# A change to a kernel

A Trainium2 kernel in raw Bass. Each change is traced through the code before it is run; then its result is given, and at the end why.

## The inputs

From the reference program:

~~~python
D_MODEL = 1024
BATCH = 1
SEQ = 2048
DEPTH = 2
DEC_BATCH = 8
DEC_SEQ = 4
PAST_LEN = 16384
PAGE_SIZE = 128
N_EVEN = (DEPTH + 1) // 2
N_ODD = DEPTH // 2
RWKV_HEAD = 64
RWKV_W = D_MODEL // 2
RWKV_HEADS = RWKV_W // RWKV_HEAD
RWKV_W_LORA = 64
RWKV_A_LORA = 64
RWKV_PROJ = 3 * RWKV_W + RWKV_W_LORA + RWKV_A_LORA
RWKV_GN_EPS = 64e-5
GLA_VW = D_MODEL // 2
GLA_KW = GLA_VW // 2
GLA_HEADS = 4
GLA_DK = GLA_KW // GLA_HEADS
GLA_DV = GLA_VW // GLA_HEADS
GLA_LORA = 16
GLA_GATE_NORM = 16.0
GLA_CHUNK = 64
GLA_PROJ = 2 * GLA_KW + GLA_VW + GLA_LORA
EVEN_WIDTH = RWKV_W + GLA_VW
EVEN_PROJ = RWKV_PROJ + GLA_PROJ + EVEN_WIDTH
CONV_C = D_MODEL
CONV_W = 31
ODD_PROJ = 3 * CONV_C
RMS_EPS = 1e-6
LN_EPS = 1e-5
kernel_name = 'hybrid_rwkv7_gla_conformer_conv_step'
_drawn_inputs = setup_inputs
def setup_inputs(seed: int = 0) -> dict:
    key = jax.random.key(seed)
    ks = iter(jax.random.split(key, 40))
    nrm = lambda shape, s: s * jax.random.normal(next(ks), shape, jnp.float32)
    E, O = N_EVEN, N_ODD
    return {
        'x_prompt': nrm((BATCH, SEQ, D_MODEL), 1.0),
        'x_sample': nrm((DEC_BATCH, DEC_SEQ, D_MODEL), 1.0),
        'state_rwkv_shift': nrm((E, DEC_BATCH, RWKV_PROJ), 1.0),
        'state_rwkv': nrm((E, DEC_BATCH, RWKV_HEADS, RWKV_HEAD, RWKV_HEAD), 0.3),
        'state_gla': nrm((E, DEC_BATCH, GLA_HEADS, GLA_DK, GLA_DV), 0.3),
        'cache_conv': nrm((O, DEC_BATCH, CONV_W - 1, CONV_C), 0.5),
        'norm_even': 1.0 + nrm((E, D_MODEL), 0.05),
        'w_in_even': nrm((E, D_MODEL, EVEN_PROJ), D_MODEL ** -0.5),
        'rwkv_mu': jax.random.uniform(next(ks), (E, RWKV_PROJ), jnp.float32),
        'rwkv_w0': nrm((E, RWKV_W), 0.5),
        'rwkv_w_up': nrm((E, RWKV_W_LORA, RWKV_W), RWKV_W_LORA ** -0.5),
        'rwkv_a0': nrm((E, RWKV_W), 0.1),
        'rwkv_a_up': nrm((E, RWKV_A_LORA, RWKV_W), RWKV_A_LORA ** -0.5),
        'rwkv_k_k': 0.85 + nrm((E, RWKV_W), 0.05),
        'rwkv_k_a': 1.0 + nrm((E, RWKV_W), 0.05),
        'rwkv_r_k': nrm((E, RWKV_HEADS, RWKV_HEAD), 0.1),
        'rwkv_ln_w': 1.0 + nrm((E, RWKV_W), 0.05),
        'rwkv_ln_b': nrm((E, RWKV_W), 0.02),
        'gla_g_up': nrm((E, GLA_LORA, GLA_KW), GLA_LORA ** -0.5),
        'gla_g_b': nrm((E, GLA_KW), 0.1),
        'gla_norm': 1.0 + nrm((E, GLA_DV), 0.05),
        'w_out_even': nrm((E, EVEN_WIDTH, D_MODEL), EVEN_WIDTH ** -0.5),
        'norm_odd': 1.0 + nrm((O, D_MODEL), 0.05),
        'w_in_odd': nrm((O, D_MODEL, ODD_PROJ), D_MODEL ** -0.5),
        'b_in_odd': nrm((O, ODD_PROJ), 0.02),
        'conv_w': nrm((O, CONV_W, CONV_C), CONV_W ** -0.5),
        'conv_b': nrm((O, CONV_C), 0.02),
        'conv_ln_w': 1.0 + nrm((O, CONV_C), 0.05),
        'conv_ln_b': nrm((O, CONV_C), 0.02),
        'w_out_odd': nrm((O, CONV_C, D_MODEL), CONV_C ** -0.5),
        'final_norm': 1.0 + nrm((D_MODEL,), 0.05),
    }
def setup_inputs(seed=0):
    import zlib
    import numpy as np
    out = dict(_drawn_inputs(seed))
    spreads = {}
    factors = {'rwkv_k_k': 5.23,
     'rwkv_ln_w': 2.949,
     'rwkv_ln_b': 7.581,
     'gla_norm': 2.932,
     'conv_b': 4.74,
     'conv_ln_w': 3.469,
     'conv_ln_b': 8.0}
    for name, (base, spread) in spreads.items():
        noise = np.random.default_rng([zlib.crc32(name.encode()), seed]).standard_normal(out[name].shape)
        drawn = base * np.exp(spread * noise) if base else spread * noise
        out[name] = __import__('jax').numpy.asarray(drawn.astype(out[name].dtype))
    for name, factor in factors.items():
        out[name] = (out[name] * factor).astype(out[name].dtype)
    return out
~~~

## The kernel

This version passes the check below. Parts that the changes do not touch are left out, as marked.

~~~python
from contextlib import ExitStack
import math
import numpy as np
import concourse.bass as bass
from concourse import mybir
F32 = mybir.dt.float32
ACT = mybir.ActivationFunctionType
ALU = mybir.AluOpType
P = 128
D = 1024
KT = D // P
SEQ = 2048
SB, SL = 8, 4
NS = SB * SL
T = SEQ + NS
BLK = 512
NB = SEQ // BLK
C = 64
NC = BLK // C
RB = 416
NRB = T // RB
# ... lines 22 to 25 left out
CW = 31
HALO = CW - 1
# ... lines 28 to 43 left out
def build(nc, A):
    ctx = ExitStack()
    with ctx:
        def sb(name, *shape):
            return ctx.enter_context(nc.sbuf_tensor(name, list(shape), F32))
# ... lines 49 to 53 left out
        ps = [ctx.enter_context(nc.psum_tensor(f"bank{i}", [P, 512], F32)) for i in range(8)]
        PJ, EB, Q = ps[0:2], ps[2:4], ps[4:8]
# ... lines 56 to 61 left out
        H = hctx.enter_context(nc.sbuf_tensor("H", [P, KT, T], F32))
# ... lines 63 to 65 left out
        ident, ident2, bones, ones = cst("ident"), cst("ident2"), cst("bones"), cst("ones")
        eps = cst("eps")
        s_ssum = sem("square_sums_ready")
        s_proj = sem("projection_ready")
# ... lines 70 to 82 left out
        s_var = sem("variance_ready")
        a_sq = sem("squares_done")
# ... lines 85 to 96 left out
        v_h = sem("normalised_done")
        v_mix = sem("mixed")
        v_cs = sem("log_decay_summed")
        v_cl = sem("key_sums_clamped")
        v_kn = sem("key_normalised")
# ... lines 102 to 113 left out
        v_o = sem("gated")
# ... lines 115 to 124 left out
        p_u = sem("glu_done")
        p_ys = sem("channel_sum_done")
        v_acc = sem("taps_added")
        s_tap = sem("tensor_taps_added")
        a_dg = sem("tap_diagonals_done")
        v_pr = sem("sample_products_done")
# ... lines 131 to 133 left out
        d_x = [sem("x_loaded0"), sem("x_loaded1")]
        d_w = sem("weights_loaded")
        d_p = sem("parameters_loaded")
        d_s = sem("states_loaded")
        d_o = sem("outputs_stored")
        d_o2 = sem("state_stored")
        d_r = sem("residual_loaded")
        d_g = sem("gate_loaded")
        d_sg = [sem("gate_stored0"), sem("gate_stored1")]
        def norm_stage():
            with nc.sbuf_tensor("xin", [P, KT, RB], F32) as xin, \
                    nc.sbuf_tensor("xsq", [P, KT, RB], F32) as xsq, \
                    nc.sbuf_tensor("rst", [P, RB], F32) as rst, \
                    nc.sbuf_tensor("gn", [P, KT], F32) as gn:
# ... lines 148 to 154 left out
                with nc.Fori(0, NRB) as b:
                    with nc.Block() as block:
                        @block.sync
                        def _(sp):
                            sp.dma_start(xin[:], A["xT"][:, :, bass.ds(b * RB, RB)]).then_inc(d_x[0], 16)
                        @block.scalar
                        def _(act):
                            act.wait_ge(d_x[0], 16)
                            nc.scalar.activation(xsq[:], xin[:], ACT.Square).then_inc(a_sq, 1)
                            act.wait_ge(s_ssum, 1)
                            nc.scalar.activation(rst[:], EB[0][:, 0:RB], ACT.Ln, scale=1.0 / D,
                                                 bias=eps[:, E_RMS:E_RMS + 1]).then_inc(a_ln, 1)
                            act.wait_ge(a_ln, 1)
# ... lines 168 to 181 stand in the diff
                                    H[:, k, bass.ds(b * RB, RB)], xin[:, k, :], gn[:, k:k + 1],
                                    rst[:], ALU.mult, ALU.mult)
                    rounds_end()
        def project(bank, w, t, cols, n, m=P):
            for k in range(KT):
# ... lines 187 to 192 stand in the diff
            with c1:
                def sb(name, *shape):
                    return c1.enter_context(nc.sbuf_tensor(name, list(shape), F32))
                W = sb("W", P, 4, D)
                LT = sb("LT", P, T)
                par = sb("rpar", P, 10)
                omm = sb("romm", P, 4)
                LU = sb("LU", P, P)
                raw = [sb(f"raw{i}", P, 1 + BLK) for i in range(3)]
                raws = [sb(f"raws{i}", P, SB, SL + 1) for i in range(3)]
# ... lines 203 to 217 left out
                r, k, v = sb("r", P, BLK), sb("k", P, BLK), sb("v", P, BLK)
                t0, t1, t2 = sb("t0", P, BLK), sb("t1", P, BLK), sb("t2", P, BLK)
                sg, aa, cs = sb("sg", P, BLK), sb("aa", P, BLK), sb("cs", P, BLK)
                eb, enb, ebm = sb("eb", P, BLK), sb("enb", P, BLK), sb("ebm", P, BLK)
                kkn, kp = sb("kkn", P, BLK), sb("kp", P, BLK)
                bv = [sb(f"bv{i}", P, BLK) for i in range(3)]
                gs = [sb(f"gs{i}", P, BLK) for i in range(3)]
                ebC = [sb(f"ebC{i}", P, SB) for i in range(2)]
                ysb = [sb(f"ysb{i}", P, BLK) for i in range(2)]
                yc, rs = sb("yc", P, BLK), sb("rs", P, BLK)
                with nc.Block() as block:
# ... lines 229 to 232 left out
                    tmp = [t2, sg]
                    @block.sync
                    def _(sp):
                        sp.dma_start(W[:, 0, :], A["w_even"][0]).then_inc(d_w, 16)
                        sp.dma_start(muL, A["mu_lora"]).then_inc(d_p, 16)
                        sp.dma_start(stg, A["shift_in"][12]).then_inc(d_p, 16)
                        sp.wait_ge(p_sh, 2)
                        sp.dma_start(A["shift_out"][12], shl).then_inc(d_o, 16)
                        sp.wait_ge(d_o, 16)
                    @block.gpsimd
                    def _(pool):
                        for z in [*ZR[2:], BKs, VSs, VS, S, BK]:
                            nc.gpsimd.memset(z[:], 0.0)
                        pool.wait_ge(d_p, 32)
                        nc.gpsimd.tensor_copy(rawL[:, :, 0:1].squeeze(2), stg).then_inc(p_set, 1)
                        pool.wait_ge(a_ev, NB + 1)
                        nc.gpsimd.tensor_copy(shl[:, 0:1], LR[:, SEQ - 1:SEQ]).then_inc(p_sh, 1)
                        pool.wait_ge(d_p, 32)
                        nc.gpsimd.tensor_copy(shl[:, 1:1 + SB], rawL[:, :, SL:SL + 1].squeeze(2)).then_inc(p_sh, 1)
                    @block.tensor
                    def _(pe):
                        pe.wait_ge(d_w, 16)
                        for b, (c0, n) in enumerate(COLS):
                            if b >= 2:
                                pe.wait_ge(a_ev, b - 1)
                            project(PJ[b % 2], W, 0, c0, n).then_inc(s_proj, 1)
                    @block.scalar
                    def _(act):
                        for b, (c0, n) in enumerate(COLS):
                            act.wait_ge(s_proj, b + 1)
                            if b < NB:
                                out, src = LR[:, c0:c0 + n], PJ[b % 2][:, 0:n]
                            else:
                                act.wait_ge(d_p, 32)
# ... lines 267 to 326 left out
        def rwkv_step(u, step, W, LT, par, omm, LU, raw, raws, shr, shi, ZRb, BKb, VSb, M, BT, UV, XX, T1, WV, W0, S,
# ... lines 328 to 336 left out
            if e is not None:
                c0, n = COLS[e]
# ... lines 339 to 824 left out
        def gla_stage():
            c1 = ExitStack()
            with c1:
                def sb(name, *shape):
                    return c1.enter_context(nc.sbuf_tensor(name, list(shape), F32))
                B = {
# ... lines 831 to 843 left out
                W, GD = B["W"], B["GD"]
# ... lines 845 to 871 left out
        def gla_step(u, step, B):
            W, GD, par, GL, Sh, Sg, AT, KT_, VT, VM = (B[x] for x in ("W", "GD", "par", "GL", "Sh", "Sg", "AT", "KT", "VT", "VM"))
            q, k, x, la, cs, eb, enb, o, sq, rs = (B[y] for y in ("q", "k", "x", "la", "cs", "eb", "enb", "o", "sq", "rs"))
# ... lines 875 to 878 left out
            if e is not None:
                c0, n = COLS[e]
# ... lines 881 to 893 left out
            with nc.Block() as block:
# ... lines 895 to 991 left out
                def _(act):
# ... lines 993 to 1024 left out
                    if c is not None:
                        for h in range(2):
                            act.wait_ge(s_Y, h + 1)
                            if g is not None:
                                act.wait_ge(v_o, 2 * h + 1)
                            nc.scalar.activation(o[h][:, 0:cn], (Q[3], Q[0])[h][:, 0:cn], ACT.Copy).then_inc(a_y, 1)
                    if e is not None:
                        for h in range(2):
                            evacuate(4 + h, gse[h][:, 0:n], ACT.Silu)
                @block.vector
                def _(dve):
                    if e is not None:
                        dve.wait_ge(s_lora, 1)
                        if step == 0:
                            dve.wait_ge(d_p, 32)
                        nc.vector.tensor_scalar(x[:, 0:n], EB[0][:, 0:n], par[:, G_GB:G_GB + 1], None, ALU.add).then_inc(v_g, 1)
# ... lines 1041 to 1048 left out
                    if e is not None:
# ... lines 1050 to 1053 left out
                        nc.vector.tensor_tensor_scan(cs[:, 0:n], rm, x[:, 0:n], 0.0, ALU.mult, ALU.add).then_inc(v_cs, 1)
                    if c is not None and not sample_c:
# ... lines 1056 to 1061 left out
                        for j in range(NC):
                            dve.wait_ge(v_S, 1 + 2 * j)
                            nc.vector.tensor_tensor(Sh[:, j + 1, :], Q[1 + j % 2][:, (j // 2) * P:(j // 2 + 1) * P], Sh[:, j, :],
                                                    ALU.add).then_inc(v_S, 1)
                            dve.wait_ge(v_S, 2 + 2 * j)
                            nc.vector.tensor_scalar(Sh[:, j + 1, :], Sh[:, j + 1, :], ec[:, j:j + 1], None, ALU.mult).then_inc(v_S, 1)
                    if sample_c:
# ... lines 1069 to 1075 left out
                        for i in range(2):
                            nc.vector.tensor_tensor(Sg[:, 4 * i:4 * i + 4, :], Q[1 + i].rearrange("p (s v) -> p s v", v=P),
                                                    Sg[:, 4 * i:4 * i + 4, :], ALU.add).then_inc(v_x1, 1)
# ... lines 1079 to 1081 left out
                    if g is not None:
                        for h in range(2):
                            dve.wait_ge(a_rs, h + 1)
                            nc.vector.tensor_tensor(rs[h][:, 0:m], o[h][:, 0:m], rs[h][:, 0:m], ALU.mult).then_inc(v_o, 1)
                            dve.wait_ge(v_o, 2 * h + 1)
                            nc.vector.scalar_tensor_tensor(rs[h][:, 0:m], rs[h][:, 0:m], par[:, G_NORM:G_NORM + 1],
                                                           B["gs"][g % 3][h][:, 0:m], ALU.mult, ALU.mult).then_inc(v_o, 1)
# ... lines 1089 to 1091 left out
                        nc.vector.tensor_tensor(QGe[:, 0:n], q[:, 0:n], eb[:, 0:n], ALU.mult).then_inc(v_zr, 1)
                        nc.vector.tensor_tensor(KGe[:, 0:n], k[:, 0:n], enb[:, 0:n], ALU.mult).then_inc(v_zr, 1)
                @block.gpsimd
                def _(pool):
                    if e is not None:
                        pool.wait_ge(a_exp, 1)
                        last = eb[:, 0:n].rearrange("p (s j) -> p s j", j=SL if sample_e else C)[:, :, -1:].squeeze(2)
                        nc.gpsimd.tensor_copy(B["ebC"][e % 2][:, :], last).then_inc(p_e, 1)
# ... lines 1100 to 1113 stand in the diff
                        load_o(sp, 0)
                        sp.dma_start(WO[:], A["w_out_even"]).then_inc(d_w, 16)
                        sp.dma_start(gno[:], A["norm_odd"]).then_inc(d_p, 16)
                        for s_, v_ in ((d_x[0], 16), (d_x[1], 16), (d_w, 16), (d_p, 16)):
                            sp.wait_ge(s_, v_)
                rounds_end()
                for step in range(NRB + 1):
                    e = step if step < NRB else None
                    g = step - 1 if step else None
# ... lines 1123 to 1164 stand in the diff
                                act.wait_ge(a_ln, 1)
                                nc.scalar.activation(rs2[:], rs2[:], ACT.Exp, scale=-0.5).then_inc(a_rs, 1)
                        @block.vector
# ... lines 1168 to 1184 stand in the diff
                    rounds_end()
        LAST_PE_TAPS = 13
        def conv_stage():
            c1 = ExitStack()
            with c1:
                def sb(name, *shape):
                    return c1.enter_context(nc.sbuf_tensor(name, list(shape), F32))
                B = {
                    "W": [sb(f"oW{i}", P, 3, D) for i in range(2)], "par": [sb(f"opar{i}", P, 4) for i in range(2)],
# ... lines 1194 to 1201 stand in the diff
                    one = (lambda a: a[t:t + 1]) if static else (lambda a: a[bass.ds(t, 1)])
                    sp.dma_start(B["W"][i][:], one(A["w_odd"]).rearrange("c j p n -> p (c j) n")).then_inc(d_w, 16)
                    sp.dma_start(B["par"][i][:], one(A["odd_par"]).rearrange("c p n -> p (c n)")).then_inc(d_p, 16)
                    sp.dma_start(B["cw"][i][:], one(A["conv_w"]).rearrange("c p n -> p (c n)")).then_inc(d_p, 16)
                with nc.Block() as block:
                    @block.sync
                    def _(sp):
                        load(sp, 0, 0, True)
                        sp.wait_ge(d_w, 16)
                        sp.wait_ge(d_p, 32)
                    @block.gpsimd
                    def _(pool):
                        nc.gpsimd.memset(ysum[:], 0.0)
                        for i in range(2):
                            nc.gpsimd.memset(B["U"][i][:, 0:HALO], 0.0)
# ... lines 1217 to 1221 left out
                    conv_step(B, j * 2 + 3, j * 2 + 2, j * 2 + 1, 1, False)
                conv_step(B, None, CT - 1, CT - 2, 0, True)
                conv_step(B, None, None, CT - 1, 1, True)
        def conv_step(B, e, c, g, i, static):
            W, par, U, Us = B["W"][i], B["par"][i], B["U"][i], B["Us"][i]
            U2, Us2, cw2, par2 = B["U"][1 - i], B["Us"][1 - i], B["cw"][1 - i], B["par"][1 - i]
            acc, accg, sg, va, gt, dg, pr = B["acc"][1 - i], B["acc"][i], B["sg"], B["va"], B["gt"], B["dg"], B["pr"]
# ... lines 1229 to 1234 stand in the diff
            last_e = e is not None and static and e == CT - 1
            with nc.Block() as block:
                @block.sync
                def _(sp):
                    if e is not None:
                        sp.dma_start(Us[:, :, 0:HALO], one(A["conv_in"], e).rearrange("c p s j -> p (c s) j")).then_inc(d_s, 16)
                    if g is not None:
                        sp.dma_start(one(A["Y"], g).rearrange("c p n -> p (c n)"), accg[:]).then_inc(d_o2, 16)
                    if e is not None and not last_e:
                        sp.dma_start(B["W"][1 - i][:], one(A["w_odd"], e + 1).rearrange("c j p n -> p (c j) n")).then_inc(d_w, 16)
                        if c is not None:
                            sp.wait_ge(v_acc, nv)
                            sp.wait_ge(v_smp, 1)
                        sp.dma_start(B["par"][1 - i][:], one(A["odd_par"], e + 1).rearrange("c p n -> p (c n)")).then_inc(d_p, 16)
                        sp.dma_start(B["cw"][1 - i][:], one(A["conv_w"], e + 1).rearrange("c p n -> p (c n)")).then_inc(d_p, 16)
                        sp.wait_ge(d_w, 16)
                        sp.wait_ge(d_p, 32)
# ... lines 1252 to 1277 stand in the diff
                        for d in range(npe):
# ... lines 1279 to 1285 stand in the diff
                            if b >= 2:
                                if t < 2:
                                    act.wait_ge(p_u, b - 1)
                                else:
                                    act.wait_ge(d_sg[b % 2], 16 * (b // 2))
                            nc.scalar.activation(dst[b % 2][:, 0:n], RING[x % NR][:, 0:n], func, bias=par[:, t:t + 1]).then_inc(a_ev, 1)
                        act.wait_ge(a_ev, 3 * b + 3)
# ... lines 1293 to 1311 stand in the diff
                def _(dve):
                    if c is None:
                        return
                    for j in range(SL):
                        nc.vector.tensor_tensor(pr[:, :, j * SB:(j + 1) * SB], Us2[:, :, j:j + CW].rearrange("p s d -> p d s"),
                                                cw2[:, :].unsqueeze(2).to_broadcast([P, CW, SB]), ALU.mult).then_inc(v_pr, 1)
                    dve.wait_ge(v_pr, SL)
                    nc.vector.tensor_reduce(accs.rearrange("p (s j) -> p j s", j=SL),
                                            pr[:, :, :].rearrange("p d (j s) -> p j s d", s=SB), mybir.AxisListType.X,
                                            ALU.add).then_inc(v_pr, 1)
                    dve.wait_ge(v_pr, SL + 1)
                    nc.vector.tensor_scalar(accs, accs, par2[:, O_CB:O_CB + 1], None, ALU.add).then_inc(v_smp, 1)
                    for d in range(npe, CW):
                        out, src, w = acc[:, 0:SEQ], U2[:, d:d + SEQ], cw2[:, d:d + 1]
                        if d == npe:
                            nc.vector.tensor_scalar(out, src, w, par2[:, O_CB:O_CB + 1], ALU.mult, ALU.add).then_inc(v_acc, 1)
                        else:
                            dve.wait_ge(v_acc, d - npe)
                            nc.vector.scalar_tensor_tensor(out, src, w, out, ALU.mult, ALU.add).then_inc(v_acc, 1)
                    dve.wait_ge(v_acc, nv)
                    for b in range(NB if npe else 0):
                        dve.wait_ge(s_tap, b + 1)
                        out = acc[:, b * BLK:(b + 1) * BLK]
                        nc.vector.tensor_tensor(out, out, Q[b][:, :], ALU.add).then_inc(v_sum, 1)
            rounds_end()
        def final_stage():
            c1 = ExitStack()
            with c1:
# ... lines 1340 to 1409 stand in the diff
                                act.wait_ge(a_ln, 1)
                                nc.scalar.activation(rsf[:], rsf[:], ACT.Exp, scale=-0.5).then_inc(a_rs, 1)
# ... lines 1412 to 1418 stand in the diff
                                act.wait_ge(a_ln, n0 + 1)
# ... lines 1420 to 1462 stand in the diff
        gla_stage()
        even_out_stage()
        conv_stage()
        hctx.close()
        final_stage()
def constants():
    K = np.zeros((P, NCONST), np.float32)
# ... lines 1470 to 1473 left out
    live = (s < NS) & (t < NS) & (s // SL == t // SL)
# ... lines 1475 to 1483 left out
    put("ones", 1.0)
    put("reset", (np.arange(BLK) % C != 0)[None, :])
    put("resets", (np.arange(NS) % SL != 0)[None, :])
    put("seq", (s < NS) & (s // SL == np.arange(SB)[None, :]))
    put("maskG", (r // C == c // C) & (r <= c))
    put("maskGs", (r < NS) & (c < NS) & (r // SL == c // SL) & (r <= c))
# ... lines 1490 to 1493 left out
def kernel(**inputs):
# ... lines 1495 to 1499 left out
    def col(x):
        return x.reshape(-1, P).T
    def pad_row(x):
        return np.concatenate([x, np.zeros_like(x[:1])], 0)
    x = np.concatenate([I["x_prompt"].reshape(SEQ, D), I["x_sample"].reshape(NS, D)], 0)
# ... lines 1505 to 1521 left out
    w_odd = np.stack([np.stack([tiles(wo[:, j * D + c * P:j * D + (c + 1) * P]) for j in range(3)]) for c in range(CT)])
    b3 = I["b_in_odd"][0].reshape(3, CT, P)
    arrays = {
        "const": constants(),
        "xT": x.T.reshape(KT, P, T).transpose(1, 0, 2),
# ... lines 1527 to 1531 left out
        "shift_in": np.stack([shift[:, a:a + P].T for a in order]),
# ... lines 1533 to 1544 left out
        "w_out_odd": tiles(I["w_out_odd"][0]),
# ... lines 1546 to 1554 left out
    A = {}
    for name, a in arrays.items():
        arrays[name] = a = np.ascontiguousarray(a)
        A[name] = nc.dram_tensor("in_" + name, a.shape, F32, kind="ExternalInput").ap()
    for name, shape in outs.items():
        A[name] = nc.dram_tensor("out_" + name, shape, F32, kind="ExternalOutput").ap()
    for name, shape in scratch.items():
        A[name] = nc.dram_tensor("tmp_" + name, shape, F32, kind="Internal").ap()
# ... lines 1563 to 1577 left out
~~~

## The check

Each version is built for the chip and then run in the instruction-level simulator with its race detector on. The run must end, and the outputs must be finite and agree with the reference within bounds. A version can fail by a data race, a semaphore race, a deadlock, NaN or inf, wrong values, a read of memory that it has not written, or a refusal by the build. The simulator fills memory that was never written with NaN and refuses most reads of bytes that still belong to an earlier tile.

## Change 1, to the kernel above

~~~diff
--- before.py
+++ after.py
@@ -168,14 +168,12 @@
                             nc.scalar.activation(rst[:], rst[:], ACT.Exp, scale=-0.5).then_inc(a_rs, 1)
                         @block.tensor
                         def _(pe):
-                            pe.wait_ge(a_sq, 1)
-                            for k in range(KT):
-                                mm = nc.tensor.matmul(EB[0][:, 0:RB], ones, xsq[:, k, :],
-                                                      start=(k == 0), stop=(k == KT - 1))
-                            mm.then_inc(s_ssum, 1)
+                            pe.wait_ge(v_cl, 1)
+                            nc.tensor.matmul(EB[0][:, 0:RB], ones, xsq[:, 0, :], start=True, stop=True).then_inc(s_ssum, 1)
                         @block.vector
                         def _(dve):
                             dve.wait_ge(d_x[0], 16)
+                            sum_tiles(dve, xsq, 1, v_pr, v_cl)
                             dve.wait_ge(a_rs, 1)
                             for k in range(KT):
                                 nc.vector.scalar_tensor_tensor(
@@ -187,6 +185,16 @@
                 mm = nc.tensor.matmul(bank[0:m, 0:n], w[:, t, k * P:k * P + m], H[:, k, cols:cols + n],
                                       start=(k == 0), stop=(k == KT - 1))
             return mm
+        def sum_tiles(dve, x, squares, halved, done, before=0):
+            dve.wait_ge(a_sq, squares)
+            w = KT // 2
+            while w > 1:
+                nc.vector.tensor_tensor(x[:, 0:w, :], x[:, 0:w, :], x[:, w:2 * w, :], ALU.add).then_inc(halved, 1)
+                before += 1
+                dve.wait_ge(halved, before)
+                w //= 2
+            nc.vector.tensor_tensor(x[:, 0, :], x[:, 0, :], x[:, 1, :], ALU.add).then_inc(done, 1)
+            return before
         COLS = [(b * BLK, BLK) for b in range(NB)] + [(SEQ, NS)]
         def rwkv_stage():
             c1 = ExitStack()
@@ -1100,14 +1108,17 @@
             rounds_end()
         BANKS = [*Q, *PJ]
         def even_out_stage():
-            with nc.sbuf_tensor("WO", [P, KT, D], F32) as WO, nc.sbuf_tensor("ob0", [P, KT, RB], F32) as ob0, \
-                    nc.sbuf_tensor("ob1", [P, KT, RB], F32) as ob1, nc.sbuf_tensor("xr0", [P, KT, RB], F32) as xr0, \
-                    nc.sbuf_tensor("xr1", [P, KT, RB], F32) as xr1, nc.sbuf_tensor("gno", [P, KT], F32) as gno, \
-                    nc.sbuf_tensor("rs2", [P, RB], F32) as rs2:
-                ob, xr = (ob0, ob1), (xr0, xr1)
+            c1 = ExitStack()
+            with c1:
+                def sb(name, *shape):
+                    return c1.enter_context(nc.sbuf_tensor(name, list(shape), F32))
+                WO = sb("WO", P, KT, D)
+                ob = [sb(f"ob{i}", P, KT, RB) for i in range(3)]
+                xr = [sb(f"xr{i}", P, KT, RB) for i in range(3)]
+                gno, rs2 = sb("gno", P, KT), sb("rs2", P, RB)
                 def load_o(sp, b):
-                    sp.dma_start(ob[b % 2][:], A["O"][:, :, b * RB:(b + 1) * RB].rearrange("k p n -> p k n")).then_inc(d_x[0], 16)
-                    sp.dma_start(xr[b % 2][:], A["xT"][:, :, b * RB:(b + 1) * RB]).then_inc(d_x[1], 16)
+                    sp.dma_start(ob[b % 3][:], A["O"][:, :, b * RB:(b + 1) * RB].rearrange("k p n -> p k n")).then_inc(d_x[0], 16)
+                    sp.dma_start(xr[b % 3][:], A["xT"][:, :, b * RB:(b + 1) * RB]).then_inc(d_x[1], 16)
                 with nc.Block() as block:
                     @block.sync
                     def _(sp):
@@ -1123,42 +1134,35 @@
                     with nc.Block() as block:
                         @block.sync
                         def _(sp):
+                            if step + 1 < NRB:
+                                load_o(sp, step + 1)
                             if g is not None:
-                                sp.dma_start(A["X2"][:, :, g * RB:(g + 1) * RB], xr[g % 2][:]).then_inc(d_o, 16)
+                                sp.dma_start(A["X2"][:, :, g * RB:(g + 1) * RB], xr[g % 3][:]).then_inc(d_o, 16)
                             if step + 1 < NRB:
-                                b = step + 1
-                                if g is not None:
-                                    sp.wait_ge(d_o, 16)
-                                    sp.wait_ge(s_ssum, 1)
-                                    sp.wait_ge(v_h, 1)
-                                load_o(sp, b)
                                 sp.wait_ge(d_x[0], 16)
                                 sp.wait_ge(d_x[1], 16)
                             if g is not None:
                                 sp.wait_ge(d_o, 16)
+                        def total(pe):
+                            pe.wait_ge(v_cl, 1)
+                            nc.tensor.matmul(EB[0][:, 0:RB], ones, ob[g % 3][:, 0, :], start=True, stop=True).then_inc(s_ssum, 1)
                         @block.tensor
                         def _(pe):
-                            if e is not None:
-                                for t in range(KT):
-                                    if t >= len(BANKS):
-                                        pe.wait_ge(v_mix, t - len(BANKS) + 1)
-                                    for k in range(KT):
-                                        mm = nc.tensor.matmul(BANKS[t % len(BANKS)][:, 0:RB], WO[:, k, t * P:(t + 1) * P],
-                                                              ob[e % 2][:, k, :], start=(k == 0), stop=(k == KT - 1))
-                                    mm.then_inc(s_proj, 1)
-                                    if t == 1 and g is not None:
-                                        sums(pe)
-                            elif g is not None:
-                                sums(pe)
-                        def sums(pe):
-                            pe.wait_ge(a_sq, 1)
-                            for k in range(KT):
-                                mm = nc.tensor.matmul(EB[0][:, 0:RB], ones, ob[g % 2][:, k, :], start=(k == 0), stop=(k == KT - 1))
-                            mm.then_inc(s_ssum, 1)
+                            for t in range(KT if e is not None else 0):
+                                if t >= len(BANKS):
+                                    pe.wait_ge(v_mix, t - len(BANKS) + 1)
+                                for k in range(KT):
+                                    mm = nc.tensor.matmul(BANKS[t % len(BANKS)][:, 0:RB], WO[:, k, t * P:(t + 1) * P],
+                                                          ob[e % 3][:, k, :], start=(k == 0), stop=(k == KT - 1))
+                                mm.then_inc(s_proj, 1)
+                                if t == 1 and g is not None:
+                                    total(pe)
+                            if e is None:
+                                total(pe)
                         @block.scalar
                         def _(act):
                             if g is not None:
-                                nc.scalar.activation(ob[g % 2][:], xr[g % 2][:], ACT.Square).then_inc(a_sq, 1)
+                                nc.scalar.activation(ob[g % 3][:], xr[g % 3][:], ACT.Square).then_inc(a_sq, 1)
                                 act.wait_ge(s_ssum, 1)
                                 nc.scalar.activation(rs2[:], EB[0][:, 0:RB], ACT.Ln, scale=1.0 / D,
                                                      bias=eps[:, E_RMS:E_RMS + 1]).then_inc(a_ln, 1)
@@ -1168,17 +1172,18 @@
                         def _(dve):
                             def add(t):
                                 dve.wait_ge(s_proj, t + 1)
-                                nc.vector.tensor_tensor(xr[e % 2][:, t, :], BANKS[t % len(BANKS)][:, 0:RB], xr[e % 2][:, t, :],
+                                nc.vector.tensor_tensor(xr[e % 3][:, t, :], BANKS[t % len(BANKS)][:, 0:RB], xr[e % 3][:, t, :],
                                                         ALU.add).then_inc(v_mix, 1)
+                            if g is not None:
+                                sum_tiles(dve, ob[g % 3], 1, v_pr, v_cl)
                             if e is not None:
                                 for t in range(2):
                                     add(t)
                             if g is not None:
                                 dve.wait_ge(a_rs, 1)
                                 for k in range(KT):
-                                    ins = nc.vector.scalar_tensor_tensor(H[:, k, g * RB:(g + 1) * RB], xr[g % 2][:, k, :], gno[:, k:k + 1],
-                                                                         rs2[:], ALU.mult, ALU.mult)
-                                ins.then_inc(v_h, 1)
+                                    nc.vector.scalar_tensor_tensor(H[:, k, g * RB:(g + 1) * RB], xr[g % 3][:, k, :], gno[:, k:k + 1],
+                                                                   rs2[:], ALU.mult, ALU.mult)
                             if e is not None:
                                 for t in range(2, KT):
                                     add(t)
@@ -1194,8 +1199,8 @@
                     "cw": [sb(f"cw{i}", P, CW) for i in range(2)],
                     "U": [sb(f"U{i}", P, HALO + SEQ) for i in range(2)],
                     "Us": [sb(f"Us{i}", P, SB, HALO + SL) for i in range(2)],
-                    "acc": [sb(f"acc{i}", P, T) for i in range(2)], "sg": [sb(f"osg{i}", P, BLK) for i in range(2)],
-                    "va": [sb(f"ova{i}", P, BLK) for i in range(2)], "gt": [sb(f"ogt{i}", P, BLK) for i in range(2)],
+                    "acc": [sb(f"acc{i}", P, T) for i in range(2)], "sg": [sb(f"osg{i}", P, RB) for i in range(2)],
+                    "va": [sb(f"ova{i}", P, RB) for i in range(2)], "gt": [sb(f"ogt{i}", P, RB) for i in range(2)],
                     "dg": sb("dg", P, LAST_PE_TAPS, P), "pr": sb("prs", P, CW, NS),
                 }
                 def load(sp, t, i, static):
@@ -1229,6 +1234,8 @@
             one = (lambda a, t: a[t:t + 1]) if static else (lambda a, t: a[bass.ds(t, 1)])
             accs = acc[:, SEQ:T]
             RING = [*PJ, *EB]
+            BLOCKS = [(b * RB, RB) for b in range(NRB)]
+            TAIL = SEQ - (NRB - 1) * RB
             NR = len(RING)
             npe = 0 if e is not None else LAST_PE_TAPS
             nv = CW - npe
@@ -1252,26 +1259,26 @@
                     if g is not None:
                         sp.wait_ge(d_o2, 16)
                     if e is not None:
-                        sp.wait_ge(p_u, NB + 1)
+                        sp.wait_ge(p_u, NRB + 1)
                         sp.dma_start(one(A["conv_p_out"], e).rearrange("c p n -> p (c n)"), U[:, SEQ:SEQ + HALO]).then_inc(d_x[0], 16)
                         sp.dma_start(one(A["conv_s_out"], e).rearrange("c p s j -> p (c s) j"), Us[:, :, SL:SL + HALO]).then_inc(d_x[0], 16)
                         sp.wait_ge(d_x[0], 32)
                 @block.tensor
                 def _(pe):
-                    for b, (c0, n) in enumerate(COLS):
+                    for b, (c0, n) in enumerate(BLOCKS):
                         if e is not None:
                             for t in range(3):
                                 x = 3 * b + t
                                 if x >= NR:
                                     pe.wait_ge(a_ev, x - NR + 1)
                                 project(RING[x % NR], W, t, c0, n).then_inc(s_proj, 1)
-                        if npe and c is not None and b < NB:
-                            if b == 0:
-                                pe.wait_ge(a_dg, npe)
-                            for d in range(npe):
-                                mm = nc.tensor.matmul(Q[b][:, :], dg[:, d, :], U2[:, d + c0:d + c0 + BLK],
-                                                      start=(d == 0), stop=(d == npe - 1))
-                            mm.then_inc(s_tap, 1)
+                    for b in range(NB if npe else 0):
+                        if b == 0:
+                            pe.wait_ge(a_dg, npe)
+                        for d in range(npe):
+                            mm = nc.tensor.matmul(Q[b][:, :], dg[:, d, :], U2[:, d + b * BLK:d + (b + 1) * BLK],
+                                                  start=(d == 0), stop=(d == npe - 1))
+                        mm.then_inc(s_tap, 1)
                 @block.scalar
                 def _(act):
                     if c is not None:
@@ -1279,7 +1286,7 @@
                             nc.scalar.activation(dg[:, d, :], ident, ACT.Copy, scale=cw2[:, d:d + 1]).then_inc(a_dg, 1)
                     if e is None:
                         return
-                    for b, (c0, n) in enumerate(COLS):
+                    for b, (c0, n) in enumerate(BLOCKS):
                         for t, (dst, func) in enumerate(((va, ACT.Identity), (sg, ACT.Sigmoid), (gt, ACT.Silu))):
                             x = 3 * b + t
                             act.wait_ge(s_proj, x + 1)
@@ -1293,19 +1300,18 @@
                         act.dma_start(one(A["SG"], e)[:, :, c0:c0 + n].rearrange("c p n -> p (c n)"),
                                       gt[b % 2][:, 0:n]).then_inc(d_sg[b % 2], 16)
                     for i_ in range(2):
-                        act.wait_ge(d_sg[i_], 16 * len(range(i_, NB + 1, 2)))
+                        act.wait_ge(d_sg[i_], 16 * len(range(i_, NRB, 2)))
                 @block.gpsimd
                 def _(pool):
                     if e is not None:
-                        for b, (c0, n) in enumerate(COLS):
+                        for b, (c0, n) in enumerate(BLOCKS):
                             pool.wait_ge(a_ev, 3 * b + 2)
-                            if b < NB:
-                                nc.gpsimd.tensor_tensor(U[:, HALO + c0:HALO + c0 + n], va[b % 2][:, 0:n], sg[b % 2][:, 0:n],
-                                                        ALU.mult).then_inc(p_u, 1)
-                            else:
-                                pool.wait_ge(d_s, 16)
-                                nc.gpsimd.tensor_tensor(Us[:, :, HALO:HALO + SL], va[b % 2][:, 0:n].rearrange("p (s j) -> p s j", j=SL),
-                                                        sg[b % 2][:, 0:n].rearrange("p (s j) -> p s j", j=SL), ALU.mult).then_inc(p_u, 1)
+                            m = n if b < NRB - 1 else TAIL
+                            nc.gpsimd.tensor_tensor(U[:, HALO + c0:HALO + c0 + m], va[b % 2][:, 0:m], sg[b % 2][:, 0:m],
+                                                    ALU.mult).then_inc(p_u, 1)
+                        pool.wait_ge(d_s, 16)
+                        nc.gpsimd.tensor_tensor(Us[:, :, HALO:HALO + SL], va[b % 2][:, m:n].rearrange("p (s j) -> p s j", j=SL),
+                                                sg[b % 2][:, m:n].rearrange("p (s j) -> p s j", j=SL), ALU.mult).then_inc(p_u, 1)
                     if g is not None:
                         nc.gpsimd.tensor_tensor(ysum[:], ysum[:], accg[:], ALU.add).then_inc(p_ys, 1)
                 @block.vector
@@ -1340,70 +1346,80 @@
                 def sb(name, *shape):
                     return c1.enter_context(nc.sbuf_tensor(name, list(shape), F32))
                 WO = sb("WO2", P, KT, D)
-                yb = [sb(f"yb{i}", P, KT, RB) for i in range(2)]
-                sgb = sb("sgb", P, KT, RB)
+                yb = [sb(f"yb{i}", P, KT, RB) for i in range(3)]
+                sgb = [sb(f"sgb{i}", P, KT, RB) for i in range(2)]
                 sq = sb("fsq", P, KT, RB)
-                xr = [sb(f"fx{i}", P, KT, RB) for i in range(3)]
+                xr = [sb(f"fx{i}", P, KT, RB) for i in range(4)]
                 rsl, rsf = sb("rsl", P, RB), sb("rsf", P, RB)
                 lw, lb, fn = sb("lw", P, KT), sb("lb", P, KT), sb("fn", P, KT)
                 def rows(a, b):
                     return a[:, :, b * RB:(b + 1) * RB]
+                def load_y(sp, b):
+                    sp.dma_start(yb[b % 3][:], A["Y"][:, :, b * RB:(b + 1) * RB].rearrange("k p n -> p k n")).then_inc(d_x[0], 16)
+                    sp.dma_start(sgb[b % 2][:], A["SG"][:, :, b * RB:(b + 1) * RB].rearrange("k p n -> p k n")).then_inc(d_g, 16)
                 with nc.Block() as block:
                     @block.sync
                     def _(sp):
-                        sp.dma_start(WO[:], A["w_out_odd"]).then_inc(d_w, 16)
+                        load_y(sp, 0)
                         for dst, name in ((lw, "ln_w"), (lb, "ln_b"), (fn, "final_norm")):
                             sp.dma_start(dst[:], A[name]).then_inc(d_p, 16)
-                        sp.wait_ge(d_w, 16)
-                        sp.wait_ge(d_p, 48)
+                        for s_, v_ in ((d_x[0], 16), (d_g, 16), (d_p, 48)):
+                            sp.wait_ge(s_, v_)
                 rounds_end()
-                for step in range(NRB + 2):
+                for step in range(NRB + 3):
                     a = step if step < NRB else None
                     e = step - 1 if 1 <= step <= NRB else None
-                    g = step - 2 if step >= 2 else None
+                    g = step - 2 if 2 <= step <= NRB + 1 else None
+                    out = step - 3 if step >= 3 else None
                     with nc.Block() as block:
                         @block.sync
                         def _(sp):
+                            if step == 0:
+                                sp.dma_start(WO[:], A["w_out_odd"]).then_inc(d_w, 16)
                             if a is not None:
-                                sp.dma_start(yb[a % 2][:], A["Y"][:, :, a * RB:(a + 1) * RB].rearrange("k p n -> p k n")).then_inc(d_x[0], 16)
-                                sp.dma_start(sgb[:], A["SG"][:, :, a * RB:(a + 1) * RB].rearrange("k p n -> p k n")).then_inc(d_g, 16)
-                                sp.dma_start(xr[a % 3][:], rows(A["X2"], a)).then_inc(d_r, 16)
-                            if g is not None:
-                                sp.wait_ge(v_o, KT)
-                                sp.dma_start(rows(A["yT"], g), xr[g % 3][:]).then_inc(d_o, 16)
-                                sp.wait_ge(d_o, 16)
+                                sp.dma_start(xr[a % 4][:], rows(A["X2"], a)).then_inc(d_r, 16)
+                            if step + 1 < NRB:
+                                load_y(sp, step + 1)
+                            if out is not None:
+                                sp.dma_start(rows(A["yT"], out), xr[out % 4][:]).then_inc(d_o, 16)
                             if a is not None:
                                 sp.wait_ge(d_r, 16)
+                            if step + 1 < NRB:
+                                sp.wait_ge(d_x[0], 16)
+                                sp.wait_ge(d_g, 16)
+                            if out is not None:
+                                sp.wait_ge(d_o, 16)
+                            if step == 0:
+                                sp.wait_ge(d_w, 16)
+                        def final_total(pe):
+                            pe.wait_ge(v_cl, 1)
+                            nc.tensor.matmul(BANKS[5][:, 0:RB], ones, sq[:, 0, :], start=True, stop=True).then_inc(s_ssum, 1)
+                        def centred_total(pe):
+                            pe.wait_ge(v_cl, 1 + (g is not None))
+                            nc.tensor.matmul(EB[1][:, 0:RB], ones, sq[:, 0, :], start=True, stop=True).then_inc(s_var, 1)
                         @block.tensor
                         def _(pe):
                             if a is not None:
                                 nc.tensor.matmul(EB[0][:, 0:RB], ones, ysum[:, a * RB:(a + 1) * RB], start=True, stop=True).then_inc(s_mean, 1)
-                            if e is not None:
-                                for t in range(KT):
-                                    if t >= 5:
-                                        pe.wait_ge(v_mix, t - 4)
-                                    for k in range(KT):
-                                        mm = nc.tensor.matmul(BANKS[t % 5][:, 0:RB], WO[:, k, t * P:(t + 1) * P], yb[e % 2][:, k, :],
-                                                              start=(k == 0), stop=(k == KT - 1))
-                                    mm.then_inc(s_proj, 1)
-                                    if t == 2 and g is not None:
-                                        final_sums(pe)
-                            elif g is not None:
-                                final_sums(pe)
-                            if a is not None:
-                                pe.wait_ge(a_sq, 1 + (g is not None))
+                            for t in range(KT if e is not None else 0):
+                                if t >= 5:
+                                    pe.wait_ge(v_mix, t - 4)
                                 for k in range(KT):
-                                    mm = nc.tensor.matmul(EB[1][:, 0:RB], ones, sq[:, k, :], start=(k == 0), stop=(k == KT - 1))
-                                mm.then_inc(s_var, 1)
-                        def final_sums(pe):
-                            pe.wait_ge(a_sq, 1)
-                            for k in range(KT):
-                                mm = nc.tensor.matmul(BANKS[5][:, 0:RB], ones, sq[:, k, :], start=(k == 0), stop=(k == KT - 1))
-                            mm.then_inc(s_ssum, 1)
+                                    mm = nc.tensor.matmul(BANKS[t % 5][:, 0:RB], WO[:, k, t * P:(t + 1) * P], yb[e % 3][:, k, :],
+                                                          start=(k == 0), stop=(k == KT - 1))
+                                mm.then_inc(s_proj, 1)
+                                if t == 1 and g is not None:
+                                    final_total(pe)
+                                if t == 3 and a is not None:
+                                    centred_total(pe)
+                            if e is None and g is not None:
+                                final_total(pe)
+                            if e is None and a is not None:
+                                centred_total(pe)
                         @block.scalar
                         def _(act):
                             if g is not None:
-                                nc.scalar.activation(sq[:], xr[g % 3][:], ACT.Square).then_inc(a_sq, 1)
+                                nc.scalar.activation(sq[:], xr[g % 4][:], ACT.Square).then_inc(a_sq, 1)
                                 act.wait_ge(s_ssum, 1)
                                 nc.scalar.activation(rsf[:], BANKS[5][:, 0:RB], ACT.Ln, scale=1.0 / D,
                                                      bias=eps[:, E_RMS:E_RMS + 1]).then_inc(a_ln, 1)
@@ -1412,7 +1428,7 @@
                             if a is not None:
                                 n0 = 1 if g is not None else 0
                                 act.wait_ge(v_yc, KT)
-                                nc.scalar.activation(sq[:], yb[a % 2][:], ACT.Square).then_inc(a_sq, 1)
+                                nc.scalar.activation(sq[:], yb[a % 3][:], ACT.Square).then_inc(a_sq, 1)
                                 act.wait_ge(s_var, 1)
                                 nc.scalar.activation(rsl[:], EB[1][:, 0:RB], ACT.Ln, scale=1.0 / D,
                                                      bias=eps[:, E_LN:E_LN + 1]).then_inc(a_ln, 1)
@@ -1420,43 +1436,50 @@
                                 nc.scalar.activation(rsl[:], rsl[:], ACT.Exp, scale=-0.5).then_inc(a_rs, 1)
                                 for k in range(KT):
                                     act.wait_ge(v_kn, k + 1)
-                                    nc.scalar.activation(yb[a % 2][:, k, :], yb[a % 2][:, k, :], ACT.Silu, scale=lw[:, k:k + 1],
+                                    nc.scalar.activation(yb[a % 3][:, k, :], yb[a % 3][:, k, :], ACT.Silu, scale=lw[:, k:k + 1],
                                                          bias=lb[:, k:k + 1]).then_inc(a_gl, 1)
                         @block.gpsimd
                         def _(pool):
                             if a is not None:
-                                pool.wait_ge(d_g, 16)
                                 for k in range(KT):
                                     pool.wait_ge(a_gl, k + 1)
-                                    nc.gpsimd.tensor_tensor(yb[a % 2][:, k, :], yb[a % 2][:, k, :], sgb[:, k, :], ALU.mult).then_inc(p_u, 1)
+                                    nc.gpsimd.tensor_tensor(yb[a % 3][:, k, :], yb[a % 3][:, k, :], sgb[a % 2][:, k, :],
+                                                            ALU.mult).then_inc(p_u, 1)
                         @block.vector
                         def _(dve):
                             n0 = 1 if g is not None else 0
                             if a is not None:
-                                dve.wait_ge(d_x[0], 16)
                                 dve.wait_ge(s_mean, 1)
                                 for k in range(KT):
-                                    nc.vector.scalar_tensor_tensor(yb[a % 2][:, k, :], EB[0][:, 0:RB], -1.0 / D, yb[a % 2][:, k, :],
+                                    nc.vector.scalar_tensor_tensor(yb[a % 3][:, k, :], EB[0][:, 0:RB], -1.0 / D, yb[a % 3][:, k, :],
                                                                    ALU.mult, ALU.add).then_inc(v_yc, 1)
                             def add(t):
                                 dve.wait_ge(s_proj, t + 1)
-                                nc.vector.tensor_tensor(xr[e % 3][:, t, :], BANKS[t % 5][:, 0:RB], xr[e % 3][:, t, :],
+                                nc.vector.tensor_tensor(xr[e % 4][:, t, :], BANKS[t % 5][:, 0:RB], xr[e % 4][:, t, :],
                                                         ALU.add).then_inc(v_mix, 1)
+                            steps = 0
+                            if g is not None:
+                                steps = sum_tiles(dve, sq, 1, v_pr, v_cl)
                             if e is not None:
-                                for t in range(4):
+                                for t in range(2):
                                     add(t)
                             if g is not None:
                                 dve.wait_ge(a_rs, 1)
                                 for k in range(KT):
-                                    nc.vector.scalar_tensor_tensor(xr[g % 3][:, k, :], xr[g % 3][:, k, :], fn[:, k:k + 1], rsf[:],
+                                    nc.vector.scalar_tensor_tensor(xr[g % 4][:, k, :], xr[g % 4][:, k, :], fn[:, k:k + 1], rsf[:],
                                                                    ALU.mult, ALU.mult).then_inc(v_o, 1)
+                            if a is not None:
+                                sum_tiles(dve, sq, n0 + 1, v_pr, v_cl, steps)
                             if e is not None:
-                                for t in range(4, KT):
+                                for t in range(2, 4):
                                     add(t)
                             if a is not None:
                                 dve.wait_ge(a_rs, n0 + 1)
                                 for k in range(KT):
-                                    nc.vector.tensor_tensor(yb[a % 2][:, k, :], yb[a % 2][:, k, :], rsl[:], ALU.mult).then_inc(v_kn, 1)
+                                    nc.vector.tensor_tensor(yb[a % 3][:, k, :], yb[a % 3][:, k, :], rsl[:], ALU.mult).then_inc(v_kn, 1)
+                            if e is not None:
+                                for t in range(4, KT):
+                                    add(t)
                     rounds_end()
         norm_stage()
         rwkv_stage()
~~~

### Trace

1. The hunks in order.
 - `norm_stage`: eight `ones` matmuls over `xsq` become a DVE tree plus one matmul; touches `xsq`, `EB[0]`, `v_pr`, `v_cl`, `s_ssum`.
 - New helper `sum_tiles`.
 - `even_out_stage`: `ob`, `xr` go to three slots, the load of `step + 1` moves to the top of the step, and `total` replaces `sums`; `v_h` goes.
 - `conv_stage`: `sg`, `va`, `gt` shrink from 512 to 416 columns.
 - `conv_step`: `BLOCKS` and `TAIL` come in; projections, evacuations and GLU go by 416 columns; the tensor taps move to their own loop; `p_u` counts to `NRB + 1`.
 - `final_stage`: `yb` has 3 slots, `sgb` 2, `xr` 4; a fourth pipeline phase `out`; `final_total` and `centred_total` use the tree.

2. `sum_tiles` arithmetic. KT = 8, so w = 4: tiles 0..3 += 4..7, `halved` = 1, wait 1. Then w = 2: tiles 0..1 += 2..3, `halved` = 2, wait 2. Then w = 1 leaves the loop and tile 0 += tile 1 raises `done`. Each read of an earlier result on the same engine follows a semaphore wait, which the Trainium skill's Vector page requires, since the DRAIN alone does not make it safe. All operands are SBUF at the same start partition. The sum over eight tiles is complete.

3. `norm_stage`. ACT writes `xsq`, `a_sq` = 1; DVE waits on it inside the helper; PE waits `v_cl` >= 1 and reads tile 0; ACT waits `s_ssum`. DVE then waits `a_rs`, whose chain needs only the `v_cl` already raised. No cycle.

4. `even_out_stage` slots. At step 2: load into slot 0, e = 2 in slot 2, g = 1 in slot 1. Could the early load hit a live slot? At step s the slots are (s+1)%3, s%3, (s-1)%3, always distinct, and `sp.wait_ge(d_x[0], 16)` and `d_x[1]` close the load within the step. The store reads `xr[g % 3]`, which nobody writes in that step.

5. Its order of waits. DVE runs the tree first, needing only `a_sq`. PE does t = 0, 1, then `total` into `EB[0]`, outside the six `BANKS`. t = 6 waits `v_mix` >= 1 and t = 7 waits 2; `add(0)` and `add(1)` precede DVE's wait on `a_rs`. At step 5, e is None and g = 4, and `total` runs alone. No cycle.
 Space: `WO` 32768, six tiles of 13312 = 79872, `H` 66560, small ones 1696, in all 180896 bytes per partition before constants and `ysum`, against about 208 KiB; NCONST and `ysum` are left out, but they fit in the about 32 KB that remains.

6. Conv blocks. `BLOCKS` starts are 0, 416, 832, 1248, 1664, each 416 wide; `TAIL` = 2048 - 1664 = 384. The last block writes `U` columns 1664..2047 past the halo from `va[:, 0:384]`; the sample write takes `va[b % 2][:, 384:416]`, 32 columns = 8 × 4, matching `Us`. `b` and `m` keep their last values, 4 and 384. `p_u` gets 5 + 1 = 6 = `NRB + 1`.
 Slot reuse: b = 2 waits `p_u` >= 1, b = 4 waits 3, each the GLU of b - 2. `gt` at b = 4 waits `d_sg[0]` >= 32, after blocks 0 and 2. The final waits are 48 and 32, from `range(i_, 5, 2)`. The tiles are exactly 416 wide. Each projection is within one bank of 512 fp32.

7. The tap loop. Old guard: `if npe and c is not None and b < NB`. New: `for b in range(NB if npe else 0):`, then `if b == 0: pe.wait_ge(a_dg, npe)`. Is `c is not None` implied by `npe`? The definition is `npe = 0 if e is not None else LAST_PE_TAPS`, with no mention of `c`. So `npe` = 13 whenever e is None.

8. The calls with e None are two: `conv_step(B, None, CT - 1, CT - 2, 0, True)` and `conv_step(B, None, None, CT - 1, 1, True)`.
 First call: c = CT - 1. ACT issues 13 `ACT.Copy` diagonals, `a_dg` = 13. PE passes, makes 4 × 13 matmuls into Q[0..3], and `s_tap` reaches 4. DVE consumes them. Good.
 Second call: c is None. ACT has `if c is not None:` around `for d in range(npe)`, then returns on `if e is None`. No increment of `a_dg` is issued in this step. PE has no early return, its projection part is skipped because e is None, and it reaches `pe.wait_ge(a_dg, 13)`.

9. Could `a_dg` still hold 13 from the first call? `rounds_end()` closes each step and its body is left out. Its effect shows in the counts: `s_proj` is awaited at `x + 1` from 1 in every `conv_step` whose `e` is not None, `v_acc` at `nv`, `p_u` at 6, `d_w` at 16 again, and the tap semaphores come from the same `sem` factory. Such waits would be meaningless after the first step unless the call clears the semaphores. With the clear, `a_dg` is 0 on entering the second call, and no other printed engine line raises it. PE waits for ever, and the end of the block cannot be reached. This follows on every schedule. Were `a_dg` left uncleared, the taps would merely write unused values into Q.

10. `final_stage`, briefly. Slots: `yb` (s+1, s, s-1)%3, `sgb` (s+1, s)%2, `xr` (s, s-1, s-2, s-3)%4, all distinct. `sq` serves two squares: the second follows ACT's wait on `s_ssum`, raised by the PE read of tile 0, itself after the first tree. The second tree starts at `steps` = 2 and waits 3 and 4 on `v_pr`; `centred_total` waits `v_cl` >= 2. DVE raises that before `add(2)`, and PE at t = 3 needs no `v_mix`, so no cycle. t = 5..7 wait `v_mix` 1..3, raised before DVE waits for the second `a_rs`. `WO` loads in step 0 and is first read in step 1.
 Space: 32768 + 10 × 13312 + 3424 = 169312 bytes plus `ysum`, with `H` closed; it fits.

11. Weighing. The trees, slots and 416-column blocks close. The lost `c is not None` leaves a PE wait on `a_dg` >= 13 with no producer in the last conv step. It stands before `final_stage`, and no race or bad value was found ahead of it. The forecast is a hang; the residual doubt is the unseen body of `rounds_end`.

Verdict before the run: it deadlocks (chance of passing: 4 in 100).

### Result

The version deadlocked.

~~~text
DeadlockException: Deadlock detected!
simulate(): machine quiescent with 40 timeline(s) still parked — deadlock:
  The program has branches, so an instruction said to be still to come may never run.
  Core 0: PE is stuck at I-7860 (Matmult, kernel.py:1279): tap_diagonals_done (Sem161) is 0 and must
~~~

## Trying a fix

Steps 7 to 9 found this fault: PE, stuck at I-7860, a Matmult, awaits `tap_diagonals_done`, which is `a_dg`, and finds it 0 with `c` None. The message is cut after "must". The tap loop needs its lost guard back.

~~~diff
--- before.py
+++ after.py
@@ -1273,5 +1273,5 @@
                                     pe.wait_ge(a_ev, x - NR + 1)
                                 project(RING[x % NR], W, t, c0, n).then_inc(s_proj, 1)
-                    for b in range(NB if npe else 0):
+                    for b in range(NB if npe and c is not None else 0):
                         if b == 0:
                             pe.wait_ge(a_dg, npe)
~~~

With `c` None, PE issues no tap and waits for no diagonal, as before the change; DVE returns at once in that step, so nothing awaits `s_tap`. The call with `c = CT - 1` is unaffected. No count or space changes. What remains is a second fault hidden behind the hang, in `final_stage`, which had not run: its slots, tree counts and waits traced clean, though a race between unwaited engines may have been missed. Chance of passing: 88 in 100.

The patched version passed the check.

The run confirms that the deadlock is gone and that nothing behind it, `final_stage` included, fails the check; the patched version was not run on a chip. The patch cures the fault: with `c` None neither the wait nor the taps are issued. It gives up nothing of the change. The definition of `npe` is another place to mend, since it could test `c` as well.

## Why change 1 failed

The rule comes from the code and the message: wherever a wait is issued, enough increments must be issued to reach its count. The old guard `if npe and c is not None and b < NB` kept the wait out of the call in which `c` is None, although `npe` was 13 there too. The Trainium skill's page on debugging hangs names unsatisfiable semaphore waits as a cause of a hang, so a chip would be expected to hang too (not run).

The trace in hindsight. The forecast was right. Steps 7 and 8 decided it: the first saw that `npe` ignores `c`, the second ran the call with both None. Step 9 rested on the left-out body of `rounds_end` and inferred the clearing from repeated counts; the printed value 0, after an earlier call that issues 13 increments, fits that inference. Its remark that uncleared taps "would merely write unused values into Q" remains a guess, not run. The space sums in steps 5 and 10 recount to 180896 and 169312 bytes, with constants and `ysum` left out.

To carry over. When a loop is moved out from under a combined guard, evaluate every dropped condition for each call of the function, the draining calls with None arguments included, and check that each wait left behind can still reach its count there; where the semaphores are cleared between calls, the increments must be issued in that same call.
